# A change to a kernel

A Trainium2 kernel in raw Bass. Each change is traced through the code before it is run; then its result is given, and at the end why.

## The inputs

From the reference program:

~~~python
D_MODEL = 1024
BATCH = 1
SEQ = 256
DEPTH = 2
N_A_LAYERS = DEPTH // 2
N_B_LAYERS = DEPTH - N_A_LAYERS
NSA_HEADS = 16
NSA_KV_HEADS = 4
NSA_GROUP = NSA_HEADS // NSA_KV_HEADS
HEAD_DIM = 64
CMP_BLOCK = 32
CMP_STRIDE = 16
SEL_BLOCK = 64
SEL_TOP_N = 16
WINDOW = 512
PHI_HIDDEN = 256
NSA_Q_W = NSA_HEADS * HEAD_DIM
NSA_KV_W = NSA_KV_HEADS * HEAD_DIM
NSA_IN_W = NSA_Q_W + 6 * NSA_KV_W + 3 * NSA_HEADS
DIFF_HEADS = 8
DIFF_QK_DIM = 64
DIFF_V_DIM = 128
DIFF_Q_W = DIFF_HEADS * 2 * DIFF_QK_DIM
DIFF_V_W = DIFF_HEADS * DIFF_V_DIM
ROT_DIM = HEAD_DIM // 4
ROPE_THETA = 500000.0
FFN_DIM = 2752
CONV_WIDTH = 3
Q_BLOCK = 128
EPS = 1e-6
NEG = -1e30
FORCE = 1e4
kernel_name = "yoco_nsa_diffattn_convglu_trunk"
_drawn_inputs = setup_inputs
def setup_inputs(seed: int = 0) -> dict:
    key = jax.random.key(seed)
    ks = jax.random.split(key, 24)
    f32 = jnp.float32
    def nrm(k, shape, fan):
        return jax.random.normal(k, shape, f32) * (fan ** -0.5)
    def gain(k, shape):
        return 1.0 + 0.02 * jax.random.normal(k, shape, f32)
    NA, NB = N_A_LAYERS, N_B_LAYERS
    return {
        "x": jax.random.normal(ks[0], (BATCH, SEQ, D_MODEL), f32),
        "attn_norm_g": gain(ks[1], (DEPTH, D_MODEL)),
        "ffn_norm_g": gain(ks[2], (DEPTH, D_MODEL)),
        "nsa_w_in": nrm(ks[3], (NA, D_MODEL, NSA_IN_W), D_MODEL),
        "nsa_w_out": nrm(ks[4], (NA, NSA_Q_W, D_MODEL), NSA_Q_W),
        "nsa_phi_pe": 0.1 * jax.random.normal(ks[5], (NA, 2, CMP_BLOCK, HEAD_DIM), f32),
        "nsa_phi_w1": nrm(ks[6], (NA, 2, CMP_BLOCK * HEAD_DIM, PHI_HIDDEN), CMP_BLOCK * HEAD_DIM),
        "nsa_phi_b1": 0.02 * jax.random.normal(ks[7], (NA, 2, PHI_HIDDEN), f32),
        "nsa_phi_w2": nrm(ks[8], (NA, 2, PHI_HIDDEN, HEAD_DIM), PHI_HIDDEN),
        "kv_norm_g": gain(ks[9], (D_MODEL,)),
        "kv_w": nrm(ks[10], (D_MODEL, DIFF_Q_W + DIFF_V_W), D_MODEL),
        "diff_w_q": nrm(ks[11], (NB, D_MODEL, DIFF_Q_W), D_MODEL),
        "diff_lambda": 0.1 * jax.random.normal(ks[12], (NB, 4, DIFF_QK_DIM), f32),
        "diff_subln_g": gain(ks[13], (NB, DIFF_V_DIM)),
        "diff_w_out": nrm(ks[14], (NB, DIFF_V_W, D_MODEL), DIFF_V_W),
        "ffn_w_in": nrm(ks[15], (DEPTH, D_MODEL, 2 * FFN_DIM), D_MODEL),
        "ffn_conv_w": nrm(ks[16], (DEPTH, CONV_WIDTH, 2 * FFN_DIM), CONV_WIDTH),
        "ffn_conv_b": 0.02 * jax.random.normal(ks[17], (DEPTH, 2 * FFN_DIM), f32),
        "ffn_w_out": nrm(ks[18], (DEPTH, FFN_DIM, D_MODEL), FFN_DIM),
        "final_norm_g": gain(ks[19], (D_MODEL,)),
    }
def setup_inputs(seed=0):
    import zlib
    import numpy as np
    out = dict(_drawn_inputs(seed))
    spreads = {}
    factors = {'attn_norm_g': 3.997,
     'nsa_phi_b1': 5.357,
     'kv_norm_g': 4.29,
     'diff_subln_g': 22.225,
     'final_norm_g': 8.031,
     'ffn_norm_g': 2.855,
     'ffn_conv_b': 3.061}
    for name, (base, spread) in spreads.items():
        noise = np.random.default_rng([zlib.crc32(name.encode()), seed]).standard_normal(out[name].shape)
        drawn = base * np.exp(spread * noise) if base else spread * noise
        out[name] = jnp.asarray(drawn.astype(out[name].dtype))
    for name, factor in factors.items():
        out[name] = (out[name] * factor).astype(out[name].dtype)
    return out
~~~

## The kernel

This version passes the check below. Parts that the changes do not touch are left out, as marked.

~~~python
import math
from contextlib import ExitStack
import numpy as np
import concourse.bass as bass
from concourse import mybir
F32 = mybir.dt.float32
F32R = mybir.dt.float32r
BF16 = mybir.dt.bfloat16
I32 = mybir.dt.int32
ALU = mybir.AluOpType
ACT = mybir.ActivationFunctionType
AX = mybir.AxisListType
P = 128
D, S = 1024, 256
TT = S // P
KT = D // P
HEADS, KVH, GROUP, HD = 16, 4, 4, 64
CMP_BLOCK, CMP_STRIDE = 32, 16
NCMP = S // CMP_STRIDE - 1
CP = NCMP + 1
PHI = 256
DH, DV = 8, 128
ROT = HD // 4
# ... lines 24 to 39 left out
GROUPS = [("cmp", 2 * KV_W), ("q", 6 * HD), ("q", 5 * HD), ("q", 5 * HD + 3 * HEADS), ("k", 2 * KV_W), ("v", 2 * KV_W)]
Q_HEAD0 = [0, 0, 6, 11]
Q_HEADS = [0, 6, 5, 5]
NG = len(GROUPS)
W = 2048
NPRM = 8
OW = D + NPRM
C_A, N_A = 0, 2 * NG
C_WO, N_WO = C_A + N_A, 4
C_F0 = C_WO + N_WO
C_KV, N_KV = C_F0 + NJ, 8
# ... lines 51 to 57 stand in the diff
O_RM = O_W2 + 2 * 2 * P
O_LAM = O_RM + 8
O_COS = O_LAM + 4 * HD
O_SIN = O_COS + TT * ROT
O_CM = O_SIN + TT * ROT
O_CV = O_CM + TT * CP
O_B1 = O_CV + TT
NCOL = O_B1 + PHI
# ... lines 66 to 72 stand in the diff
proj_act proj_dve rope_t1 rope_t2 rope_done gate_z gate_e gate_e1 gates_ready
pair_T pair_act pair_dve blocks_ready zero phi_k_in phi_v_in
qT_bank qT_act qT_dve kT_bank kT_act kT_dve
hid_z hid_z2 hid_w hid_y hid_t hid_ready hidT_bank hidT_ready kcmp_bank kcmp_ready vcmp_bank vcmp_ready
cmp_scores cmp_masked cmp_max cmp_shift cmp_exp cmp_sum cmp_recip cmp_gate cmp_valid cmp_p cmpT_bank cmpT_ready
# ... lines 78 to 84 left out
def build(nc, a_x, a_cols, a_ident, a_mask, a_groups, a_phi, a_wo, a_ffn_in, a_ffn_out, a_kv, a_dq, a_do, a_final, a_out):
    with ExitStack() as ctx:
        def sb(name, shape, dt=F32):
            return ctx.enter_context(nc.sbuf_tensor(name, shape, dt))
        sem = {n: ctx.enter_context(nc.semaphore(n)) for n in SEMS}
        stage_full = [sem["stage0_full"], sem["stage1_full"]]
# ... lines 91 to 93 left out
        ident = sb("ident", [P, P])
        identb = sb("identb", [P, P], BF16)
        cmask = sb("cmask", [P, P], BF16)
        stage = sb("stage", [P, 2, W])
        stage_out = sb("stage_out", [P, 2, OW])
        phi_k1 = sb("phi_k1", [P, W])
# ... lines 100 to 110 left out
        keysT = sb("keysT", [P, 2048])
# ... lines 112 to 115 left out
        vals = sb("vals", [P, TT, 1024])
        arena = sb("arena", [P, 6144])
        stat = sb("stat", [P, 660])
        gates = sb("gates", [P, TT, HEADS, 3])
        rope_t = sb("rope_t", [P, 2, TT, 8, ROT])
        psA = ctx.enter_context(nc.psum_tensor("psA", [P, 4, 512], F32))
        psT = ctx.enter_context(nc.psum_tensor("psT", [P, 2, 512], F32))
# ... lines 123 to 128 stand in the diff
        blocks = arena[:, 3072:5120].rearrange("p (v m h i) -> p v m h i", v=2, m=CP, h=KVH)
        probs = arena[:, 0:2048].rearrange("p (s h t k) -> p s h t k", s=2, h=2, t=2)
        pT = arena[:, 2048:6144].rearrange("p (s t h q) -> p s t h q", s=2, t=4, h=4)
        aT = arena[:, 2048:3072].rearrange("p (s h b q) -> p s h b q", s=2, h=2, b=2)
        conv = arena[:, 0:1024].rearrange("p (s g q) -> p s g q", s=2, g=2)
        silu = arena[:, 1024:1536].rearrange("p (s q) -> p s q", s=2)
        prod = arena[:, 1536:2048].rearrange("p (s q) -> p s q", s=2)
        squares = arena[:, 2048:4096].rearrange("p (t c) -> p t c", t=TT)
        u_part = arena[:, 4096:4608].rearrange("p (g q) -> p g q", g=2)
        u_sum = arena[:, 4608:5120].rearrange("p (g q) -> p g q", g=2)
        kcT = rope_t[:, 1, 1, :, :].rearrange("p (e g) c -> p e g c", e=2)
        tokA_flat = tokA[:, :, :, :].rearrange("p t h d -> p (t h d)")
        tokB_flat = tokB[:, :, :, :].rearrange("p t h d -> p (t h d)")
# ... lines 142 to 151 stand in the diff
        o_tok = tokB_flat.rearrange("p (t h d) -> p t h d", t=TT, h=DH)
        final_g = tokA_flat[:, 0:D]
        vals_nsa = vals[:, :, 0:2 * KV_W].rearrange("p t (y g d) -> p t y g d", y=2, g=KVH)
# ... lines 155 to 182 left out
        w2 = cols[:, O_W2:O_RM].rearrange("p (v t d) -> p v t d", v=2, t=2)
        rowmask = cols[:, O_RM:O_LAM]
        b1 = cols[:, O_B1:NCOL]
        def gain(off, k):
            return cols[:, off + k:off + k + 1]
        def rsqrt(eng, m, t, out, step, before, done, fused=True):
# ... lines 189 to 212 left out
        def heads_rstd(eng, h0, nh, step, done, n=0, fused=True):
# ... lines 214 to 220 left out
            if fused:
                eng.scalar_tensor_tensor(ms_, t_, EPS / LAM_OUT ** 2, ms_, ALU.mult, ALU.add).then_inc(sem[step], 1)
                before += 3
            else:
                eng.tensor_scalar(t_, t_, EPS / LAM_OUT ** 2, None, ALU.mult).then_inc(sem[step], 1)
                eng.wait_ge(sem[step], before + 3)
                eng.tensor_tensor(ms_, ms_, t_, ALU.add).then_inc(sem[step], 1)
# ... lines 228 to 231 left out
        def scale_heads(eng, b, done):
            hs = slice(2 * b, 2 * b + 2)
            r_sub = rstd_sub.rearrange("p (t h) -> p t h", t=TT)
            eng.tensor_tensor(o_tok[:, :, hs, :], o_tok[:, :, hs, :], r_sub[:, :, hs].unsqueeze(3).to_broadcast([P, TT, 2, DV]),
                              ALU.mult).then_inc(sem[done], 1)
        block = ctx.enter_context(nc.Block())
        @block.sync
        def _(sp):
# ... lines 240 to 256 stand in the diff
                    for i in range(4):
                        sp.dma_start(stage[:, 0, i * w4 // 4:(i + 1) * w4 // 4], a_groups[0][i]).then_inc(
                            sem[("piece0_in", "piece1_in", "piece2_in", "stage0_full")[i]], 16)
                    for t in range(TT):
                        sp.dma_start(x[:, t, D // 2:D], a_x[1, t]).then_inc(sem["xr_in"], 16)
# ... lines 262 to 267 left out
                if s == 2:
                    sp.dma_start(cols[:, O_PE:NCOL], a_cols[:, O_PE:NCOL]).then_inc(sem["params_in"], 16)
                    sp.dma_start(cmask[:, :], a_mask).then_inc(sem["mask_in"], 16)
# ... lines 271 to 279 stand in the diff
            ffn_out = a_ffn_out.rearrange("l j p c -> (l j) p c")
            def load_ffn(layer, first):
                f0 = layer * NJ
                for j in range(2):
                    load_main(first + j, a_ffn_in[layer, j], W)
                    if layer:
                        sp.wait_ge(sem["out_lo"], f0 + j - 1)
                    sp.dma_start(stage_out[:, j, :], a_ffn_out[layer, j]).then_inc(stage_out_full[j], 16)
                with sp.Fori(f0, f0 + NJ - 3, 2) as n:
                    for b in range(2):
                        sp.wait_ge(sem["in_lo"], n + (first - f0 + b + 1))
# ... lines 291 to 296 stand in the diff
            for i in range(N_DO):
                load_main(C_DO + i, a_do[i], W)
            sp.wait_ge(sem["dk_bank"], 4)
            sp.dma_start(final_g, a_final).then_inc(sem["final_in"], 16)
            load_ffn(1, C_F1)
            for i, cs in enumerate(OUT_PIECES):
                sp.wait_ge(sem["out0_ready"], i + 1)
                sp.dma_start(a_out[0][:, cs], x[:, 0, cs]).then_inc(sem["stored"], 16)
            sp.wait_ge(sem["out1_ready"], 1)
            sp.dma_start(a_out[1][:, OUT_DVE], x[:, 1, OUT_DVE]).then_inc(sem["stored"], 16)
            sp.wait_ge(sem["stored"], 16 * (len(OUT_PIECES) + 1))
            sp.wait_ge(sem["stored1"], 16)
        @block.tensor
        def _(pe_):
            mm = pe_.matmul
# ... lines 312 to 316 left out
            def wait_chunk(s):
                pe_.wait_ge(sem["in_hi"], 2 * (s + 1))
                pe_.wait_ge(sem["in_lo"], s + 1)
# ... lines 320 to 348 left out
                            pe_.wait_ge(sem["in_lo" if k == 3 else "first_lo"], half + 1 if k == 3 else 3 * half + k + 1)
# ... lines 350 to 360 left out
            def out_part(s0, h_hi, h_lo, h_waits, per_chunk, c, t, ks):
# ... lines 362 to 365 left out
                for k in ks:
                    kk = 2 * c + k
                    for n in range(2):
                        cs = slice(k * D + n * 512, k * D + n * 512 + 512)
# ... lines 370 to 381 left out
            def ffn(layer, first):
# ... lines 383 to 385 left out
                def up(j, b, h_waits=None, halves=True):
                    slot = (first + b) % 2
                    pe_.wait_ge(sem["in_hi"], 2 * j + 2 * (first + 1))
                    pe_.wait_ge(sem["in_lo"], j + (first + 1))
                    for g in range(2):
                        for k in range(KT):
# ... lines 392 to 394 left out
                            cs = slice(k * 2 * P + g * P, k * 2 * P + g * P + P)
                            o = (psT, psO)[g][:, b, :]
                            if halves:
# ... lines 398 to 400 left out
                                for k2 in (k - 1, k):
                                    cs = slice(k2 * 2 * P + g * P, k2 * 2 * P + g * P + P)
# ... lines 403 to 410 left out
                def up_last():
                    slot = (first + 1) % 2
                    pe_.wait_ge(sem["in_hi"], 2 * (first + NJ))
                    pe_.wait_ge(sem["in_lo"], first + NJ)
                    pe_.wait_ge(sem["u_sum"], sums(NJ - 3) + 2)
                    for k in range(KT):
                        cs = slice(k * P, (k + 1) * P)
# ... lines 418 to 455 left out
            def q_transposes(banks):
                for i in banks:
                    if i < 2:
                        pe_.wait_ge(sem["pair_act"], 4)
                        pe_.wait_ge(sem["pair_dve"], 4)
                    if i >= 4:
                        pe_.wait_ge(sem["qT_act"], i // 2 - 1)
                        pe_.wait_ge(sem["qT_dve"], i // 2 - 1)
                    src = tokB if i % 2 else tokA
                    for mi in range(2):
                        m = 2 * (i // 2) + mi
                        for t in range(TT):
                            last = pe_.transpose(free_banks[i % 4][:, (mi * TT + t) * P:(mi * TT + t + 1) * P],
                                                 src[:, t, 2 * m:2 * m + 2, :].rearrange("p h d -> p (h d)"), ident[:, :])
                    last.then_inc(sem["qT_bank"], 1)
# ... lines 471 to 473 left out
            def x_rest():
                pe_.wait_ge(sem["xr_in"], 16 * TT)
                for t in range(TT):
                    xT_part(x, t, range(KT // 2, KT))
            warm_up(4)
            for t in range(TT):
# ... lines 480 to 491 stand in the diff
                    for v in range(2):
                        for pr in range(2):
                            for t in range(TT):
                                last = pe_.transpose(psT[:, v, (pr * TT + t) * P:(pr * TT + t + 1) * P],
# ... lines 496 to 504 stand in the diff
                pe_.wait_ge(sem["qT_dve"], 4)
                for y in range(2):
                    for t in range(TT):
                        last = pe_.transpose(psT[:, pr, (y * TT + t) * P:(y * TT + t + 1) * P],
                                             k_tok[:, t, 4 * y + 2 * pr:4 * y + 2 * pr + 2, :].rearrange("p h d -> p (h d)"), ident[:, :])
# ... lines 510 to 513 left out
            def nsa_scores(u):
                g, t, m2 = UNITS[u]
                m, nk = 2 * g + m2, (t + 1) * P
                if u < 2:
                    pe_.wait_ge(sem["proj_act"], NG - 1 + u)
                    pe_.wait_ge(sem["proj_dve"], NG - 1 + u)
                else:
                    pe_.wait_ge(sem["negmax"], u - 1)
                    pe_.wait_ge(sem["probs"], 4 * (u - 1))
                pe_.wait_ge(sem[("kT_act", "kT_dve")[g % 2]], 2 * (g // 2 + 1))
                for y in range(2):
                    for e in range(2):
                        rows = slice(e * 64, e * 64 + 64)
                        k0 = g * 512 + y * S
                        mm(psA[:, 2 * (u % 2) + e, y * S:y * S + nk], qrT[rows, m, t * P:(t + 1) * P], keysT[rows, k0:k0 + nk],
                           start=y == 0, stop=False)
                for e in range(2):
                    bank = psA[:, 2 * (u % 2) + e, :].rearrange("p (y k) -> p y k", y=2)
                    last = mm(bank[:, :, t * P:nk], identb[:, :], cmask2, start=False, stop=True)
                last.then_inc(sem["scores"], 1)
            def nsa_transpose(u):
                nb = UNITS[u][1] + 1
                pe_.wait_ge(sem["scaled_p"], 4 * (u + 1))
                if u >= 1:
                    pe_.wait_ge(sem["pT_act"], u)
                    pe_.wait_ge(sem["pT_dve"], u)
                for e in range(2):
                    for y in range(2):
                        for b in range(nb):
                            i = y * nb + b
                            last = pe_.transpose(psT[:, e, i * P:(i + 1) * P], probs[:, u % 2, e, y, b * P:(b + 1) * P], ident[:, :])
                last.then_inc(sem["pT_bank"], 1)
# ... lines 546 to 563 left out
                    last.then_inc(sem["oT_bank"], 1)
            def cmp_scores():
                for t in range(TT):
                    for m in range(KT):
# ... lines 568 to 604 stand in the diff
                              hidTv[:, c, g, :, :].rearrange("p r c -> p (r c)"),
# ... lines 606 to 625 stand in the diff
                nsa_transpose(u)
                if u == 4:
                    pe_.wait_ge(sem["cmpT_ready"], 1)
                    nsa_pv(0, 1)
# ... lines 630 to 674 left out
                    pe_.wait_ge(sem["proj_act"], NG + 3 + u)
                    pe_.wait_ge(sem["proj_dve"], NG + 3 + u)
# ... lines 677 to 691 left out
                    pe_.wait_ge(sem["proj_act"], NG + g - 1)
                    pe_.wait_ge(sem["proj_dve"], NG + g - 1)
# ... lines 694 to 696 left out
                    pe_.wait_ge(sem["proj_act"], NG + 4)
                    pe_.wait_ge(sem["proj_dve"], NG + 4)
# ... lines 699 to 764 left out
        def _(act):
# ... lines 766 to 817 left out
            def ffn(layer, first, normalise):
# ... lines 819 to 831 left out
                def step(j, b, split_next=True, split_wout=True, halves=True):
# ... lines 833 to 835 left out
                    for g in range(2):
                        if g == 1:
                            act.wait_ge(sem["in_used"], j + (first + 1))
                        src = (psT, psO)[g][:, b, 0:S]
                        if halves:
                            act.activation(u_part[:, g, :], (psT, psO)[g][:, b, S:2 * S], ACT.Copy).then_inc(sem["u_part"], 1)
                            src = u_sum[:, g, :]
# ... lines 843 to 858 left out
                def last_steps():
# ... lines 860 to 882 left out
                    for h, done in enumerate(("last_hi", "out_hi")):
                        cs = slice(h * D // 2, (h + 1) * D // 2)
# ... lines 885 to 920 left out
            for c in range(N_A):
                if c % 2 and c < N_A - 1:
                    g = c // 2
                    kind, width = GROUPS[g]
# ... lines 925 to 927 left out
                    for t in range(TT):
# ... lines 929 to 932 left out
                        if kind == "q":
                            nh, h0 = Q_HEADS[g], Q_HEAD0[g]
                            if g == 3:
                                act.activation(gz[:, t, :], bank[:, nh * HD:width], ACT.Copy, scale=r).then_inc(sem["gate_z"], 1)
# ... lines 937 to 940 left out
                    last.then_inc(sem["proj_act"], 1)
                    if g == 3:
                        act.wait_ge(sem["gate_z"], 2)
                        act.activation(gz, gz, ACT.Exp, scale=-1.0).then_inc(sem["gate_e"], 1)
                if c + 2 < N_A:
                    split(c + 2)
                if c == 3:
                    for v in range(2):
                        act.wait_ge(sem["pair_T"], v + 1)
                        for r in range(2):
                            act.activation(pairs[r * 64:r * 64 + 64, v, 0:KVH:2, :].rearrange("p h (t u) -> p h t u", t=TT),
                                           psT[0:64, v, :].rearrange("p (h t r u) -> p r h t u", h=2, t=TT, r=2)[:, r],
                                           ACT.Copy).then_inc(sem["pair_act"], 1)
                if c in (9, 10):
# ... lines 955 to 960 stand in the diff
                    act.activation(keysT[e * 64:e * 64 + 64, 2 * pr * 512:(2 * pr + 1) * 512], psT[0:64, pr, :],
                                   ACT.Copy).then_inc(sem["kT_act"], 1)
            act.wait_ge(sem["in_used"], N_A)
            act.activation(vals_nsa[:, 1, :, :, :].rearrange("p y g d -> p (y g d)"), psA[:, 3, :], ACT.Copy, scale=rstd[:, 1:2]).then_inc(sem["proj_act"], 1)
            def exps(u, t, pre, waits_free, banks=None):
                nk = (t + 1) * P
                banks = psA[:, 2 * (u % 2):2 * (u % 2) + 2, :] if banks is None else banks
                act.wait_ge(sem[pre + "negmax"], u + 1)
                waits_free(u)
                for e in range(2):
                    for y in range(2):
                        act.activation(probs[:, u % 2, e, y, 0:nk], banks[:, e, y * S:y * S + nk], ACT.Exp,
                                       bias=nmx[:, u, 2 * e + y:2 * e + y + 1],
                                       accum_out=den[:, u, 2 * e + y:2 * e + y + 1]).then_inc(sem[pre + "probs"], 1)
            def free_nsa(u):
# ... lines 976 to 978 left out
            def nsa_rest(u):
                t, m2 = (u // 2) % 2, u % 2
                nb = t + 1
                act.wait_ge(sem["pT_bank"], u + 1)
                if u >= 4 and m2 == 0:
                    act.wait_ge(sem["oT_bank"], u // 2 - 1)
                act.activation(pT[:, (u // 2) % 2, 0:2 * nb, 2 * m2, :], psT[:, 0, 0:2 * nb * P].rearrange("p (i q) -> p i q", q=P),
                               ACT.Copy).then_inc(sem["pT_act"], 1)
            def oT_hi(w):
                g, t = w // TT, w % TT
                act.wait_ge(sem["oT_bank"], w + 1)
                act.activation(hB_hi[:, 2 * g:2 * g + 2, t * P:(t + 1) * P], psO[:, w % 2, 0:S].rearrange("p (m q) -> p m q", m=2),
                               ACT.Copy).then_inc(sem["oT_hi"], 2)
            def copy_vcmp(rs):
# ... lines 993 to 1025 stand in the diff
                    oT_hi(0)
                if u + 2 < NU:
                    exps(u + 2, ((u + 2) // 2) % 2, "", free_nsa)
                if u >= 5 and u % 2 == 1:
# ... lines 1030 to 1043 left out
            for c in range(12):
                g = c // 2
                if c % 2:
                    act.wait_ge(sem["in_used"], C_KV + c + 1)
                    for t in range(TT):
                        bank = psA[:, 2 * (g % 2) + t, :]
                        r = rstd[:, t:t + 1]
                        if g < 4:
                            dst = tokA if g < 2 else tokB
# ... lines 1053 to 1056 left out
                    last.then_inc(sem["proj_act"], 1)
# ... lines 1058 to 1089 left out
            def heads_hi(b):
                act.wait_ge(sem["oT2_bank"], b + 1)
                act.activation(hB_hi[:, 2 * b:2 * b + 2, :].rearrange("p m q -> p (m q)"), free_banks[b], ACT.Copy,
                               scale=gain(O_SG, 0)).then_inc(sem["oT_hi"], 1)
# ... lines 1094 to 1116 left out
        def _(dve):
            sub = ALU.subtract
            def split(s, halves=(0, 1)):
                n, w = stage_of(s), width_of(s)
                for h in halves:
                    cs = slice(h * w // 2, (h + 1) * w // 2)
# ... lines 1123 to 1125 left out
                        last.then_inc(sem["in_lo"], 1)
            def split_piece(s, i):
                cs = slice(i * width_of(0) // 4, (i + 1) * width_of(0) // 4)
                dve.wait_ge(sem["in_hi" if i % 2 else "first_hi"], 2 * s + i // 2 + 1)
                dve.tensor_tensor(win_lo[:, s, cs], stage[:, s, cs], win_hi[:, s, cs].bitcast(F32), sub).then_inc(
                    sem["in_lo" if i == 3 else "first_lo"], 1)
# ... lines 1132 to 1197 left out
            def ffn(layer, first, normalise):
# ... lines 1199 to 1205 left out
                        last.then_inc(sem["in_lo"], 1)
# ... lines 1207 to 1241 left out
                def last_steps():
# ... lines 1243 to 1266 left out
                    for h, (ready, count) in enumerate((("last_hi", layer + 1), ("out_hi", f0 + NJ))):
                        cs = slice(h * D // 2, (h + 1) * D // 2)
# ... lines 1269 to 1299 left out
            dve.memset(blocks[:, :, :, :, NCMP:CP], 0.0).then_inc(sem["zero"], 1)
            for c in range(N_A):
                g = c // 2
                kind, width = GROUPS[g]
# ... lines 1304 to 1306 left out
                        dve.wait_ge(sem["params_in"], 16)
                    if kind == "q":
                        nh, h0 = Q_HEADS[g], Q_HEAD0[g]
                        dve.wait_ge(sem["proj_act"], g + 1)
                        for t in range(TT):
                            last = dve.tensor_copy(tokB[:, t, h0:h0 + nh, ROT:HD], tokA[:, t, h0:h0 + nh, ROT:HD])
                        last.then_inc(sem["proj_dve"], 1)
                    elif kind == "k":
                        dve.wait_ge(sem["proj_act"], g + 1)
                        dve.sem_inc(sem["proj_dve"], 1)
                    else:
                        dve.sem_inc(sem["proj_dve"], 1)
# ... lines 1319 to 1330 left out
                if c in (6, 8):
                    dve.wait_ge(sem["pair_act"], 4)
                    dve.wait_ge(sem["pair_dve"], 4)
                    for v in (c // 2 - 3,):
                        for mh in range(2):
                            src = pairs[:, v, :, 8 * mh:8 * mh + 8 * NCMP].rearrange("p h (i m) -> p m h i", m=8)
                            for h in range(KVH):
                                last = dve.tensor_tensor(blocks[:, v, 8 * mh:8 * mh + 8, h, 0:NCMP], src[:, :, h, :],
                                                  pe[:, v, 8 * mh:8 * mh + 8].unsqueeze(2).to_broadcast([P, 8, NCMP]), ALU.add)
                            last.then_inc(sem["blocks_ready"], 1)
                if c == 7:
                    dve.wait_ge(sem["gate_e"], 1)
# ... lines 1343 to 1352 stand in the diff
                    dve.tensor_copy(keysT[e * 64:e * 64 + 64, (2 * pr + 1) * 512:(2 * pr + 2) * 512], psT[64:128, pr, :]).then_inc(sem["kT_dve"], 1)
            dve.wait_ge(sem["in_used"], N_A)
            dve.wait_ge(sem["rstd"], 1)
            dve.tensor_scalar(vals_nsa[:, 0, :, :, :].rearrange("p y g d -> p (y g d)"), psA[:, 2, :], rstd[:, 0:1], None, ALU.mult).then_inc(sem["proj_dve"], 1)
            lam_in = cols[:, O_LAM:O_COS].rearrange("p (a b d) -> p a b d", a=2, b=2)
            dve.tensor_tensor(rope_t[:, 0, :, 0:4, :].rearrange("p a h r -> p a (h r)"), lam_in[:, :, 0, :], lam_in[:, :, 1, :], ALU.mult).then_inc(sem["lam_prod"], 1)
            dve.wait_ge(sem["lam_prod"], 1)
            dve.tensor_reduce(lam2, rope_t[:, 0, :, 0:4, :].rearrange("p a h r -> p a (h r)"), AX.X, ALU.add).then_inc(sem["lam_sum"], 2)
            dve.memset(kcT, 0.0).then_inc(sem["zero"], 1)
            def maxima(u, t, pre, banks=None):
                nk = (t + 1) * P
                banks = psA[:, 2 * (u % 2):2 * (u % 2) + 2, :] if banks is None else banks
                dve.wait_ge(sem[pre + "scores"], u + 1)
                dve.tensor_reduce(nmx[:, u, :], banks.rearrange("p e (y k) -> p (e y) k", y=2)[:, :, 0:nk],
                                  AX.X, ALU.max, negate=True).then_inc(sem[pre + "negmax"], 1)
# ... lines 1368 to 1378 left out
            def scale_probs(u):
                g, t, m2 = u // 4, (u // 2) % 2, u % 2
                reciprocals(u, "")
                h0 = 2 * (2 * g + m2)
                dve.tensor_tensor(fac[:, u, :].rearrange("p (e y) -> p e y", e=2), rec[:, u, :].rearrange("p (e y) -> p e y", e=2),
                                  gates[:, t, h0:h0 + 2, 1:3], ALU.mult).then_inc(sem["factor"], 1)
                dve.wait_ge(sem["factor"], u + 1)
                for e in range(2):
                    for y in range(2):
                        pr_ = probs[:, u % 2, e, y, 0:(t + 1) * P]
                        dve.tensor_scalar(pr_, pr_, fac[:, u, 2 * e + y:2 * e + y + 1], None, ALU.mult).then_inc(sem["scaled_p"], 1)
            def copy_pT(u):
                m2, nb = u % 2, (u // 2) % 2 + 1
                dve.wait_ge(sem["pT_bank"], u + 1)
# ... lines 1393 to 1420 stand in the diff
            dve.tensor_tensor(cmp_s, psO[:, 0, :].rearrange("p (t h c) -> p t h c", t=TT, h=HEADS), mk, ALU.add).then_inc(sem["cmp_masked"], 1)
            dve.wait_ge(sem["cmp_masked"], 1)
# ... lines 1423 to 1431 stand in the diff
            dve.reciprocal(crec, csum).then_inc(sem["cmp_recip"], 1)
            dve.wait_ge(sem["cmp_recip"], 1)
# ... lines 1434 to 1441 stand in the diff
            for u in range(4, NU):
                if u < NU - 2:
                    maxima(u + 2, ((u + 2) // 2) % 2, "")
                if u < NU - 1:
                    scale_probs(u + 1)
# ... lines 1447 to 1471 left out
            for c in range(12):
                g = c // 2
                if c % 2:
                    dve.wait_ge(sem["in_used"], C_KV + c + 1)
                    if g < 4:
                        dst = tokA if g < 2 else tokB
                        dve.wait_ge(sem["proj_act"], NG + g + 1)
                        dve.sem_inc(sem["proj_dve"], 1)
# ... lines 1480 to 1483 left out
                        dve.tensor_scalar(vals[:, 0, (g - 4) * 512:(g - 3) * 512], psA[:, 2 * (g % 2), :], rstd[:, 0:1], None, ALU.mult).then_inc(sem["proj_dve"], 1)
# ... lines 1485 to 1580 left out
    last = fin[..., full:].transpose(0, 2, 1, 3, 4).reshape(2, 1, P, KT * P)
# ... lines 1582 to 1585 left out
    last = taps[..., full:].transpose(0, 2, 3, 1).reshape(2, 1, P, 4)
# ... lines 1587 to 1590 left out
    w2 = i["nsa_phi_w2"][0].reshape(2, 2, P, 1, HD)
    w2 = np.broadcast_to(w2, (2, 2, P, 2, HD)).transpose(2, 0, 1, 3, 4).reshape(P, -1)
# ... lines 1593 to 1604 left out
    b1 = np.repeat(i["nsa_phi_b1"][0], P // 2, axis=0)
# ... lines 1606 to 1627 left out
~~~

## The check

Each version is built for the chip and then run in the instruction-level simulator with its race detector on. The run must end, and the outputs must be finite and agree with the reference within bounds. A version can fail by a data race, a semaphore race, a deadlock, NaN or inf, wrong values, a read of memory that it has not written, or a refusal by the build. The simulator fills memory that was never written with NaN and refuses most reads of bytes that still belong to an earlier tile. The race detector takes semaphore waits and drains, with what follows from them, as order. Queue order serves between TensorE's matmuls and transposes, except in the row-tile case below; on another engine it does not order a compute instruction's write after an earlier compute instruction's read, whatever the distance. It also counts as data races, when nothing orders them, two engines on one PSUM bank and 32-partition quadrant, reads included; two matmuls from different row tiles of one tiling mode into one bank and quadrant; and two Pool instructions in which different Q7 cores both read or both write the same 16 partitions, the cores being counted from each operand's start partition. A wait on an engine's compute instruction covers its earlier compute instructions. Most reads of SBUF or PSUM bytes last written under another tensor's name are refused, padding included.

## Change 1, to the kernel above

~~~diff
--- before.py
+++ after.py
@@ -51,7 +51,6 @@
 C_DQ, N_DQ = C_KV + N_KV, 4
 C_DO, N_DO = C_DQ + N_DQ, 4
 C_F1 = C_DO + N_DO
-N_PHI = 2
 O_AG, O_FG, O_KG, O_SG = 0, 2 * KT, 4 * KT, 5 * KT
 O_PE = O_SG + 1
 O_W2 = O_PE + 2 * CP
@@ -66,7 +65,7 @@
 def width_of(s):
     return 4 * GROUPS[s // 2][1] if s < N_A else W
 def stage_of(s):
-    return s if s < C_WO else s + N_PHI
+    return s
 SEMS = """x0_in x1_in xr_in piece0_in piece1_in piece2_in first_hi first_lo gains_in params_in ident_in mask_in identb_ready final_in stage0_full stage1_full stage_out0_full stage_out1_full phi_used
 in_hi in_lo in_used out_hi last_hi out_lo out_used conv_params
 newton norm_step xT_bank xT_hi xT_lo square mean_sq eps_ready mean0 root rstd rstd_t scaled_dve scaled_act y_ready
@@ -123,6 +122,8 @@
         psO = ctx.enter_context(nc.psum_tensor("psO", [P, 2, 512], F32))
         free_banks = [psT[:, 0], psT[:, 1], psO[:, 0], psO[:, 1]]
         phi_v1 = stage_out[:, :, :].rearrange("p b c -> p (b c)")[:, 0:W]
+        phi_k0 = keysT[:, :]
+        phi_v0 = vals[:, :, :].rearrange("p t c -> p (t c)")
         kvc = arena[:, 0:1024].rearrange("p (t c) -> p t c", t=TT)
         k_tok = arena[:, 1024:2048].rearrange("p (t h d) -> p t h d", t=TT, d=HD)
         pairs = arena[:, 2048:3072].rearrange("p (v h u) -> p v h u", v=2, h=KVH)
@@ -142,10 +143,10 @@
         cmp_s = tokA_flat[:, 0:512].rearrange("p (t h c) -> p t h c", t=TT, h=HEADS)
         cmp_p = tokA_flat[:, 512:1024].rearrange("p (t h c) -> p t h c", t=TT, h=HEADS)
         cmp_pT = tokA_flat[:, 1024:1536].rearrange("p (t b q) -> p t b q", t=TT, b=2)
-        hid = tokA_flat[:, 0:PHI]
-        hid_a = tokA_flat[:, 512:512 + PHI]
-        hid_b = tokA_flat[:, 1024:1024 + PHI]
-        hidT = tokA_flat[:, 1536:1664].rearrange("p (t c) -> p t c", t=2)
+        hid = arena[:, 5120:5120 + PHI]
+        hid_a = arena[:, 5376:5376 + PHI]
+        hid_b = arena[:, 5632:5632 + PHI]
+        hidT = arena[:, 5888:6016].rearrange("p (t c) -> p t c", t=2)
         hidTv = arena[:, 3072:4096].rearrange("p (t g r c) -> p t g r c", t=2, g=KVH, r=8)
         vcmp = tokB_flat[:, 0:HEADS * HD].rearrange("p (h d) -> p h d", h=HEADS)
         xs = tokB_flat.rearrange("p (t c) -> p t c", t=TT)
@@ -240,17 +241,10 @@
             sp.dma_start(ident[:, :], a_ident).then_inc(sem["ident_in"], 16)
             for t in range(TT):
                 sp.dma_start(x[:, t, 0:D // 2], a_x[0, t]).then_inc(sem[f"x{t}_in"], 16)
-            def load(n, dst, src, prev_s, prev_phi):
-                if prev_s is not None:
-                    sp.wait_ge(sem["in_lo"], prev_s + 1)
-                if prev_phi is not None:
-                    sp.wait_ge(sem["phi_used"], prev_phi + 1)
-                sp.dma_start(dst, src).then_inc(stage_full[n % 2], 16)
             def load_main(s, src, width):
-                n = stage_of(s)
-                prev_phi = n - 2 - N_A if C_WO <= s < C_WO + 2 else None
-                prev_s = s - 2 if s >= 2 and prev_phi is None else None
-                load(n, stage[:, n % 2, 0:width], src, prev_s, prev_phi)
+                if s >= 2:
+                    sp.wait_ge(sem["in_lo"], s - 1)
+                sp.dma_start(stage[:, s % 2, 0:width], src).then_inc(stage_full[s % 2], 16)
             for s in range(N_A):
                 w4 = width_of(s)
                 if s == 0:
@@ -271,9 +265,9 @@
                 if 3 <= s < 11:
                     i = s - 3
                     cs = slice(i % 4 * 512, (i % 4 + 1) * 512)
-                    sp.dma_start((phi_k1, phi_v1)[i // 4][:, cs], a_phi[1 + 2 * (i // 4)][:, cs]).then_inc(sem[("phi_k_in", "phi_v_in")[i // 4]], 16)
-            for i in range(N_PHI):
-                load(N_A + i, stage[:, i % 2, 0:W], a_phi[2 * i], N_A - 2 + i, None)
+                    half = 1 - i // 4
+                    sp.dma_start((phi_k0, phi_k1)[half][:, cs], a_phi[half][:, cs]).then_inc(sem["phi_k_in"], 16)
+                    sp.dma_start((phi_v0, phi_v1)[half][:, cs], a_phi[2 + half][:, cs]).then_inc(sem["phi_v_in"], 16)
             for i in range(N_WO):
                 load_main(C_WO + i, a_wo[i], W)
             ffn_in = a_ffn_in.rearrange("l j p c -> (l j) p c")
@@ -291,6 +285,7 @@
                         sp.dma_start(stage[:, b, :], ffn_in[2 + b:][n]).then_inc(stage_full[b], 16)
                         sp.wait_ge(sem["out_lo"], n + (b + 1))
                         sp.dma_start(stage_out[:, b, :], ffn_out[2 + b:][n]).then_inc(stage_out_full[b], 16)
+            sp.wait_ge(sem["phi_used"], 1)
             load_ffn(0, C_F0)
             for i in range(N_KV + N_DQ):
                 load_main(C_KV + i, a_dq[i - 4] if 4 <= i < 8 else a_kv[i if i < 4 else i - N_DQ], W)
@@ -480,12 +475,31 @@
                 pe_.wait_ge(sem[f"x{t}_in"], 16)
                 xT_part(x, t, range(KT // 2))
             warm_up(6)
+            def phi_products():
+                pe_.wait_ge(sem["blocks_ready"], 4)
+                pe_.wait_ge(sem["phi_k_in"], 128)
+                pe_.wait_ge(sem["phi_v_in"], 128)
+                for m in range(CP):
+                    for v, pieces in enumerate(((phi_k0, phi_k1), (phi_v0, phi_v1))):
+                        last = mm(psO[v * 64:v * 64 + 64, 0, 0:PHI], blocks[:, v, m, :, :].rearrange("p h i -> p (h i)"),
+                                  pieces[m // 8][:, m % 8 * PHI:(m % 8 + 1) * PHI], start=m == 0, stop=m == CP - 1)
+                last.then_inc(sem["phi_used"], 1)
+            def hid_T():
+                pe_.wait_ge(sem["hid_ready"], 1)
+                pe_.wait_ge(sem["proj_act"], 5)
+                pe_.wait_ge(sem["proj_dve"], 5)
+                for c in range(2):
+                    last = pe_.transpose(psA[:, 0, 0:256].rearrange("p (v c x) -> p c v x", v=2, c=2)[:, c], hid[:, c * P:(c + 1) * P], ident[:, :])
+                last.then_inc(sem["hidT_bank"], 1)
+            def last_transposes():
+                q_transposes(range(4, 8))
+                hid_T()
             for g, (_, width) in enumerate(GROUPS):
                 if g >= 2:
                     pe_.wait_ge(sem["proj_act"], g - 1)
                     pe_.wait_ge(sem["proj_dve"], g - 1)
                 project(2 * g, hA_hi, hA_lo, [psA[:, 2 * (g % 2) + t, 0:width] for t in range(TT)], width, 4,
-                        0 if g == 0 else None, (lambda: q_transposes(range(4, 8))) if g == 5 else None, x_rest if g == 0 else None)
+                        0 if g == 0 else None, last_transposes if g == 5 else None, x_rest if g == 0 else None)
                 if g == 1:
                     pe_.wait_ge(sem["proj_act"], 1)
                     perm = ident[:, :].rearrange("p (u r) -> p r u", r=2)
@@ -496,9 +510,12 @@
                                                      kvc[:, t, v * KV_W + pr * P:v * KV_W + (pr + 1) * P], perm)
                         last.then_inc(sem["pair_T"], 1)
                 if g == 4:
+                    phi_products()
                     pe_.wait_ge(sem["proj_act"], 4)
                     pe_.wait_ge(sem["rope_done"], 3)
-                    q_transposes(range(4))
+                    q_transposes(range(2))
+                    pe_.wait_ge(sem["hid_z"], 1)
+                    q_transposes(range(2, 4))
             pe_.wait_ge(sem["rope_done"], 4)
             for pr in range(2):
                 pe_.wait_ge(sem["qT_act"], 4)
@@ -568,37 +585,22 @@
                         last = mm(psO[:, 0, t * S + m * 2 * CP:t * S + (m + 1) * 2 * CP].rearrange("p (e c) -> p e c", e=2),
                                   qT[:, m, t * P:(t + 1) * P], kcT[:, :, m // 2, :], start=True, stop=True)
                 last.then_inc(sem["cmp_scores"], 1)
-            def phi_half(half, w_k, w_v):
-                for m in range(8):
-                    mg = 8 * half + m
-                    for v, w in enumerate((w_k, w_v)):
-                        last = mm(psO[v * 64:v * 64 + 64, 0, 0:PHI], blocks[:, v, mg, :, :].rearrange("p h i -> p (h i)"),
-                                  w[:, m * PHI:(m + 1) * PHI], start=half == 1 and m == 0, stop=half == 0 and m == 7)
-                        if half == 0 and m == 7:
-                            last.then_inc(sem["phi_used"], 1)
-            pe_.wait_ge(sem["blocks_ready"], 4)
-            pe_.wait_ge(sem["phi_k_in"], 64)
-            pe_.wait_ge(sem["phi_v_in"], 64)
-            phi_half(1, phi_k1, phi_v1)
-            nsa_scores(0)
-            nsa_scores(1)
-            for v in range(2):
-                pe_.wait_ge(stage_full[v], 16 * ((N_A + v) // 2 + 1))
-            phi_half(0, stage[:, 0, :], stage[:, 1, :])
-            nsa_transpose(0)
-            nsa_scores(2)
-            nsa_transpose(1)
-            pe_.wait_ge(sem["hid_ready"], 1)
-            for c in range(2):
-                last = pe_.transpose(psO[:, 1, 0:256].rearrange("p (v c x) -> p c v x", v=2, c=2)[:, c], hid[:, c * P:(c + 1) * P], ident[:, :])
-            last.then_inc(sem["hidT_bank"], 1)
-            nsa_scores(3)
+            def cmp_T():
+                pe_.wait_ge(sem["cmp_p"], 1)
+                pe_.wait_ge(sem["vcmp_ready"], 8)
+                for t in range(TT):
+                    for b in range(2):
+                        last = pe_.transpose(psO[:, 1, (2 * t + b) * P:(2 * t + b + 1) * P],
+                                             cmp_p[:, t, 8 * b:8 * b + 8, :].rearrange("p h c -> p (h c)"), ident[:, :])
+                last.then_inc(sem["cmpT_bank"], 1)
             pe_.wait_ge(sem["params_in"], 16)
             pe_.wait_ge(sem["hidT_ready"], 1)
             for c in range(2):
-                last = mm(psO[:, 0, 0:64], w2[:, 0, c, :], hidT[:, c, :], start=c == 0, stop=c == 1)
+                last = mm(psA[:, 1, 0:64], w2[:, 0, c, :], hidT[:, c, :], start=c == 0, stop=c == 1)
             last.then_inc(sem["kcmp_bank"], 1)
             pe_.wait_ge(sem["hidT_ready"], 2)
+            pe_.wait_ge(sem["qT_act"], 4)
+            pe_.wait_ge(sem["qT_dve"], 4)
             for g in range(KVH):
                 for c in range(2):
                     last = mm(psO[:, 1, g * HD:(g + 1) * HD],
@@ -606,20 +608,20 @@
                               w2[:, 1, c, 0:HD], start=c == 0, stop=c == 1)
             last.then_inc(sem["vcmp_bank"], 1)
             pe_.wait_ge(sem["kcmp_ready"], 2)
+            nsa_scores(0)
+            nsa_scores(1)
             cmp_scores()
-            nsa_scores(4)
-            nsa_transpose(2)
+            nsa_transpose(0)
+            nsa_scores(2)
+            nsa_transpose(1)
+            nsa_scores(3)
             pe_.wait_ge(sem["cmp_masked"], 1)
             nsa_pv(0, 0)
+            nsa_transpose(2)
+            nsa_scores(4)
+            cmp_T()
+            nsa_transpose(3)
             nsa_scores(5)
-            nsa_transpose(3)
-            pe_.wait_ge(sem["cmp_p"], 1)
-            pe_.wait_ge(sem["vcmp_ready"], 8)
-            for t in range(TT):
-                for b in range(2):
-                    last = pe_.transpose(psO[:, 1, (2 * t + b) * P:(2 * t + b + 1) * P],
-                                         cmp_p[:, t, 8 * b:8 * b + 8, :].rearrange("p h c -> p (h c)"), ident[:, :])
-            last.then_inc(sem["cmpT_bank"], 1)
             for u in range(4, len(UNITS)):
                 if u + 2 < len(UNITS):
                     nsa_scores(u + 2)
@@ -955,6 +957,15 @@
                     for i in range(4 * (c - 9), 4 * (c - 9) + 4, 2):
                         act.wait_ge(sem["qT_bank"], i + 1)
                         act.activation(qT[:, i:i + 2, :].rearrange("p m q -> p (m q)"), free_banks[i % 4], ACT.Copy).then_inc(sem["qT_act"], 1)
+                if c == 9:
+                    act.wait_ge(sem["hid_y"], 1)
+                    act.activation(hid_b, hid_a, ACT.Tanh, scale=math.sqrt(2 / math.pi)).then_inc(sem["hid_t"], 1)
+                if c == 10:
+                    act.wait_ge(sem["hidT_bank"], 1)
+                    act.activation(hidT.rearrange("p t c -> p (t c)"), psA[:, 0, 0:128], ACT.Copy, scale=0.5).then_inc(sem["hidT_ready"], 1)
+                    act.activation(hidTv.rearrange("p t g r c -> p (t g) r c"),
+                                   psA[:, 0, 128:256].rearrange("p (x c) -> p x c", c=CP).unsqueeze(2).to_broadcast([P, 2 * KVH, 8, CP]),
+                                   ACT.Copy, scale=0.5).then_inc(sem["hidT_ready"], 1)
             for pr in range(2):
                 act.wait_ge(sem["kT_bank"], pr + 1)
                 for e in range(2):
@@ -993,33 +1004,25 @@
                 for r in rs:
                     act.activation(vcmp[:, r:HEADS:8, :], psO[:, 1, 0:KVH * HD].rearrange("p (g d) -> p g d", g=KVH)[:, r // 4:KVH:2], ACT.Copy,
                                    scale=rowmask[:, r:r + 1]).then_inc(sem["vcmp_ready"], 1)
+            act.wait_ge(sem["vcmp_bank"], 1)
+            copy_vcmp(range(2))
             exps(0, 0, "", free_nsa)
+            copy_vcmp(range(2, 4))
             exps(1, 0, "", free_nsa)
             nsa_rest(0)
-            act.wait_ge(sem["hid_y"], 1)
-            act.activation(hid_b, hid_a, ACT.Tanh, scale=math.sqrt(2 / math.pi)).then_inc(sem["hid_t"], 1)
-            nsa_rest(1)
-            act.wait_ge(sem["hidT_bank"], 1)
-            act.activation(hidT.rearrange("p t c -> p (t c)"), psO[:, 1, 0:128], ACT.Copy, scale=0.5).then_inc(sem["hidT_ready"], 1)
-            act.activation(hidTv.rearrange("p t g r c -> p (t g) r c"),
-                           psO[:, 1, 128:256].rearrange("p (x c) -> p x c", c=CP).unsqueeze(2).to_broadcast([P, 2 * KVH, 8, CP]),
-                           ACT.Copy, scale=0.5).then_inc(sem["hidT_ready"], 1)
-            exps(2, 1, "", free_nsa)
-            act.wait_ge(sem["vcmp_bank"], 1)
-            act.wait_ge(sem["params_in"], 16)
-            copy_vcmp(range(2))
-            exps(3, 1, "", free_nsa)
-            copy_vcmp(range(2, 4))
-            nsa_rest(2)
             act.wait_ge(sem["cmp_shift"], 1)
             act.activation(cmp_p, cmp_s, ACT.Exp, scale=SCALE).then_inc(sem["cmp_exp"], 1)
+            exps(2, 1, "", free_nsa)
             copy_vcmp(range(4, 6))
+            nsa_rest(1)
+            copy_vcmp(range(6, 8))
+            exps(3, 1, "", free_nsa)
+            nsa_rest(2)
             exps(4, 0, "", free_nsa)
-            copy_vcmp(range(6, 8))
+            act.wait_ge(sem["cmpT_bank"], 1)
+            act.activation(cmp_pT.rearrange("p t b q -> p (t b q)"), psO[:, 1, :], ACT.Copy).then_inc(sem["cmpT_ready"], 1)
             nsa_rest(3)
             exps(5, 0, "", free_nsa)
-            act.wait_ge(sem["cmpT_bank"], 1)
-            act.activation(cmp_pT.rearrange("p t b q -> p (t b q)"), psO[:, 1, :], ACT.Copy).then_inc(sem["cmpT_ready"], 1)
             for u in range(4, NU):
                 nsa_rest(u)
                 if u == 4:
@@ -1343,10 +1346,22 @@
                     dve.tensor_scalar(gz, gz, 1.0, None, ALU.add).then_inc(sem["gate_e1"], 1)
                     dve.wait_ge(sem["gate_e1"], 1)
                     dve.reciprocal(gates[:, :, :, :].rearrange("p t h c -> p t (h c)"), gz).then_inc(sem["gates_ready"], 1)
+                if c == 9:
+                    dve.wait_ge(sem["phi_used"], 1)
+                    dve.tensor_tensor(hid, psO[:, 0, 0:PHI], b1, ALU.add).then_inc(sem["hid_z"], 1)
+                    dve.wait_ge(sem["hid_z"], 1)
+                    dve.tensor_tensor(hid_a, hid, hid, ALU.mult).then_inc(sem["hid_z2"], 1)
+                    dve.wait_ge(sem["hid_z2"], 1)
+                    dve.tensor_scalar(hid_b, hid_a, 0.044715, 1.0, ALU.mult, ALU.add).then_inc(sem["hid_w"], 1)
+                    dve.wait_ge(sem["hid_w"], 1)
+                    dve.tensor_tensor(hid_a, hid_b, hid, ALU.mult).then_inc(sem["hid_y"], 1)
                 if c in (9, 10):
                     for i in range(4 * (c - 9) + 1, 4 * (c - 9) + 5, 2):
                         dve.wait_ge(sem["qT_bank"], i + 1)
                         dve.tensor_scalar(qrT[:, i - 1:i + 1, :].rearrange("p m q -> p (m q)"), free_banks[i % 4], SCALE, None, ALU.mult).then_inc(sem["qT_dve"], 1)
+                if c == 9:
+                    dve.wait_ge(sem["hid_t"], 1)
+                    dve.scalar_tensor_tensor(hid, hid_b, 1.0, hid, ALU.add, ALU.mult).then_inc(sem["hid_ready"], 1)
             for pr in range(2):
                 dve.wait_ge(sem["kT_bank"], pr + 1)
                 for e in range(2):
@@ -1393,28 +1408,12 @@
                 if u >= 4 and m2 == 0:
                     dve.wait_ge(sem["oT_bank"], u // 2 - 1)
                 dve.tensor_copy(pT[:, (u // 2) % 2, 0:2 * nb, 2 * m2 + 1, :], psT[:, 1, 0:2 * nb * P].rearrange("p (i q) -> p i q", q=P)).then_inc(sem["pT_dve"], 1)
+            dve.wait_ge(sem["kcmp_bank"], 1)
+            for e in range(2):
+                dve.tensor_copy(kcT[e * 64:e * 64 + 64, e, :, :].rearrange("p g c -> p (g c)"), psA[e * 64:e * 64 + 64, 1, 0:64]).then_inc(sem["kcmp_ready"], 1)
             maxima(0, 0, "")
             maxima(1, 0, "")
             scale_probs(0)
-            scale_probs(1)
-            dve.wait_ge(sem["phi_used"], N_PHI)
-            dve.tensor_tensor(hid, psO[:, 0, 0:PHI], b1, ALU.add).then_inc(sem["hid_z"], 1)
-            dve.wait_ge(sem["hid_z"], 1)
-            dve.tensor_tensor(hid_a, hid, hid, ALU.mult).then_inc(sem["hid_z2"], 1)
-            dve.wait_ge(sem["hid_z2"], 1)
-            dve.tensor_scalar(hid_b, hid_a, 0.044715, 1.0, ALU.mult, ALU.add).then_inc(sem["hid_w"], 1)
-            dve.wait_ge(sem["hid_w"], 1)
-            dve.tensor_tensor(hid_a, hid_b, hid, ALU.mult).then_inc(sem["hid_y"], 1)
-            copy_pT(0)
-            dve.wait_ge(sem["hid_t"], 1)
-            dve.scalar_tensor_tensor(hid, hid_b, 1.0, hid, ALU.add, ALU.mult).then_inc(sem["hid_ready"], 1)
-            copy_pT(1)
-            maxima(2, 1, "")
-            dve.wait_ge(sem["kcmp_bank"], 1)
-            for e in range(2):
-                dve.tensor_copy(kcT[e * 64:e * 64 + 64, e, :, :].rearrange("p g c -> p (g c)"), psO[e * 64:e * 64 + 64, 0, 0:64]).then_inc(sem["kcmp_ready"], 1)
-            maxima(3, 1, "")
-            scale_probs(2)
             bc = [P, TT, HEADS, CP]
             dve.wait_ge(sem["cmp_scores"], 1)
             mk = cols[:, O_CM:O_CM + TT * CP].rearrange("p (t c) -> p t c", t=TT).unsqueeze(2).to_broadcast(bc)
@@ -1423,9 +1422,9 @@
             dve.tensor_reduce(cmx, cmp_s, AX.X, ALU.max).then_inc(sem["cmp_max"], 1)
             dve.wait_ge(sem["cmp_max"], 1)
             dve.tensor_tensor(cmp_s, cmp_s, cmx.unsqueeze(3).to_broadcast(bc), sub).then_inc(sem["cmp_shift"], 1)
-            copy_pT(2)
-            maxima(4, 0, "")
-            scale_probs(3)
+            scale_probs(1)
+            copy_pT(0)
+            maxima(2, 1, "")
             dve.wait_ge(sem["cmp_exp"], 1)
             dve.tensor_reduce(csum, cmp_p, AX.X, ALU.add).then_inc(sem["cmp_sum"], 1)
             dve.wait_ge(sem["cmp_sum"], 1)
@@ -1434,8 +1433,14 @@
             dve.tensor_tensor(cfac, crec, gates[:, :, :, 0], ALU.mult).then_inc(sem["cmp_gate"], 1)
             dve.wait_ge(sem["cmp_gate"], 1)
             dve.tensor_tensor(cfac, cfac, cols[:, O_CV:O_CV + TT].unsqueeze(2).to_broadcast([P, TT, HEADS]), ALU.mult).then_inc(sem["cmp_valid"], 1)
+            copy_pT(1)
+            maxima(3, 1, "")
+            scale_probs(2)
             dve.wait_ge(sem["cmp_valid"], 1)
             dve.tensor_tensor(cmp_p, cmp_p, cfac.unsqueeze(3).to_broadcast(bc), ALU.mult).then_inc(sem["cmp_p"], 1)
+            copy_pT(2)
+            maxima(4, 0, "")
+            scale_probs(3)
             copy_pT(3)
             maxima(5, 0, "")
             scale_probs(4)
~~~

### Trace

1. Hunks in diff order.
- `N_PHI` is removed and `stage_of(s)` returns `s`.
- Views `phi_k0` on `keysT` and `phi_v0` on `vals` are added. `hid`, `hid_a`, `hid_b`, `hidT` move from `tokA` to arena 5120..6015.
- SP: `load_main` waits `in_lo` ≥ s-1. Phi pieces go to four 2048-wide buffers on `phi_k_in`/`phi_v_in`. `phi_used` is waited on before `load_ffn(0, ...)`.
- PE: `phi_products` (psO bank 0) and `hid_T` (psA bank 0) move into the projections. kcmp uses psA bank 1, vcmp uses psO bank 1. Unit order changes.
- ACT: tanh goes to c==9, hidT copies to c==10. vcmp copies, exps and cmp_pT are reordered.
- DVE: the hid chain goes to c==9. The kcT copies now come ahead of `maxima(0)`, and the compressed softmax moves earlier.

2. Are the phi pieces right? For s=3..10, i=0..7. i=0..3 gives half=1 and i=4..7 gives half=0, columns 0, 512, 1024, 1536. Each semaphore gets 8*16=128, and PE waits 128 on both. The old code had k in `a_phi[0]`,`[1]` and v in `[2]`,`[3]`; `a_phi[half]` and `a_phi[2 + half]` agree. m=0 uses piece 0 columns 0..255, m=7 columns 1792..2047, m=15 piece 1 at the same end. `vals` flattened is 2*1024=2048. Closed.

3. Can keysT or vals be overwritten too early? keysT copies wait for `kT_bank`, issued by PE after `phi_products`. The vals copies wait `in_used` ≥ 12, whose last increment is in group 5. Both waits cover the phi matmuls. The stage_out reload waits `phi_used` ≥ 1, carried by the last matmul. Closed.

4. Staging counts: s=12 waits `in_lo` ≥ 11, so chunk 10 has left slot 0. Removing two loads takes one fill from each slot, and `stage_of` drops by two to match. Uses of `stage_of` in the ffn lines are left out.

5. psO bank 0 is `free_banks[2]`. v=0 writes partitions 0-63, v=1 64-127, each with `start` only at m=0. The Trainium skill's PSUM page keeps accumulation groups in different quadrants independent. DVE reads the bank and increments `hid_z`; PE waits `hid_z` before transposes 2 and 3. Closed.

6. Does c==9 deadlock? PE needs `blocks_ready` 4, from DVE at c=6 and c=8, then issues `phi_used`. DVE runs to `hid_y`, waits `qT_bank` 2 and 4, then `hid_t`. ACT waits `qT_bank` 1 and 3, then `hid_y`. PE gives 2, sees `hid_z`, gives 4. DVE finishes `hid_ready`. At c=10 transposes 4..7 need qT counts 1 and 2, already there; then hid_T runs and ACT takes `hidT_bank`. No cycle.

7. psA bank 0 in `hid_T`: group 4 used banks 0 and 1, and `proj_act`/`proj_dve` ≥ 5 release them. Group 5 uses 2 and 3. kcmp into bank 1 is after that; scores(0) into 0 and 1 follows `hidT_ready` 2 and `kcmp_ready` 2. Scores(1) waits for 6 on both projection counters. Closed.

8. Arena: blocks end at 5120, so hid begins outside them. hidTv at 3072..4095 overwrites blocks only after `hidT_bank`, which covers the phi reads. pT slot 0 holds only t=0 units, two blocks: 2048..3071. pT slot 1 (4096..6143) is first written for u=2, after `pT_bank` 3, which PE issues after the kcmp and vcmp products. Some uses of the other arena views are left out.

9. vcmp writes psO bank 1 after `qT_act` and `qT_dve` 4. ACT's rowmask read lost its own `params_in` wait, but `vcmp_bank` follows PE's `params_in` wait. `cmp_T` waits `vcmp_ready` 8: pairs 0-2, 2-4, 4-6, 6-8 give 8. Closed.

10. Unit order. T0 needs scaled_p 4; scores2 needs negmax 1 and probs 4; T1 needs scaled_p 8 and pT 1. cmp_scores is issued before T0, so DVE reaches `cmp_shift` and ACT `cmp_exp` before exps 2. DVE maxima(2) precedes its `cmp_exp` wait. scores3 needs probs 8. T2 needs scaled_p 12 after maxima(3), which has scores 4. scores4, cmp_p, cmp_T, T3 (16), scores5 (probs 16) follow. ACT exps 4 gets negmax 5 from maxima(4), before ACT waits `cmpT_bank`. No cycle in the printed lines; the inner waits of `nsa_pv` and `free_nsa` are left out.

11. kcT on DVE: `dve.memset(kcT, 0.0).then_inc(sem["zero"], 1)` writes all of `rope_t[:, 1, 1]`. The next printed DVE instructions to execute are now `dve.wait_ge(sem["kcmp_bank"], 1)` and `dve.tensor_copy(kcT[e * 64:e * 64 + 64, e, :, :]...)`, which write part of the same bytes. Does anything order the two writes? `kcmp_bank` comes from PE after `hidT_ready` 1, which ACT issues at c==10. PE's earlier waits are `kT_bank`-side ones, `rope_done`, `qT_*` and `params_in`. No printed wait on that path depends on the memset, which DVE issues after `lam_sum`. `proj_dve` 6 is before the memset and only waited in scores(1), later. No wait on `zero` is printed here; lines 1368 to 1378 sit between two function definitions.

12. Did the old code order them? There, DVE waited `hid_z`, `hid_z2` and `hid_w`, its own later instructions, before the kcT copies. A wait on those covers the earlier memset. That block moved to c==9, ahead of the memset, and the cover went with it. PE can reach kcmp while DVE is still in the memset. The Trainium skill's VectorE page warns that DRAIN is no data-visibility fence between dependent ops without a semaphore. It speaks of read-after-write; it does not say that two adjacent writes are ordered. The check counts waits and drains as order, and queue order between compute instructions only for TensorE's matmuls and transposes, except in the row-tile case.

13. The rest of the DVE chain: `hid_a` is rewritten after `hid_w`, `hid` after `hid_t`, `cmp_p` after `cmp_valid`, and `cfac` after `cmp_gate`. All close.

14. Weighing: values, counts and progress close on the printed lines. The one open place is the write after write on `kcT` between the memset and the copy, neighbours on VectorE with no wait covering the first. It stands on every schedule if the detector judges same-engine writes by waits. The forecast is a data race there, with real uncertainty about whether queue order is accepted for two writes.

Verdict before the run: it fails with a data race (chance of passing: 46 in 100).

### Result

The version failed with a data race.

~~~text
RaceCondition: Single-core race (core 0)
WRITE(rope_t) without proper synchronization with prior op WRITE(rope_t) which is DVE instruction #98, but this WRITE is only synchronized with DVE instructions through #96.
Prior Instruction I-4294 : DVE Memset out=[dt.float32@rope_t_set+384:[[512, 128], [1, 128]]] mode=Const constant=0  update:S[zero]++1
Current Instruction I-4297 : DVE TensorCopy wait:S[kcmp_bank]>=1 out=[dt.float32@rope_t_set+384:[[512, 64], [1, 64]]] in=[dt.float32@psA_set+512:[[2048, 64], [1, 64]]]  update:S[kcmp_ready]++1
~~~

## Trying a fix

Steps 11 and 12 found this: memset #98 (I-4294) and copy I-4297 both write `kcT`; the `lam_prod` wait covers only through #96. Issued before the `lam_prod` product, the memset is covered by that existing wait, without relying on the `zero` total in left-out lines.

~~~diff
--- before.py
+++ after.py
@@ -1371,8 +1371,8 @@
             dve.tensor_scalar(vals_nsa[:, 0, :, :, :].rearrange("p y g d -> p (y g d)"), psA[:, 2, :], rstd[:, 0:1], None, ALU.mult).then_inc(sem["proj_dve"], 1)
             lam_in = cols[:, O_LAM:O_COS].rearrange("p (a b d) -> p a b d", a=2, b=2)
+            dve.memset(kcT, 0.0).then_inc(sem["zero"], 1)
             dve.tensor_tensor(rope_t[:, 0, :, 0:4, :].rearrange("p a h r -> p a (h r)"), lam_in[:, :, 0, :], lam_in[:, :, 1, :], ALU.mult).then_inc(sem["lam_prod"], 1)
             dve.wait_ge(sem["lam_prod"], 1)
             dve.tensor_reduce(lam2, rope_t[:, 0, :, 0:4, :].rearrange("p a h r -> p a (h r)"), AX.X, ALU.add).then_inc(sem["lam_sum"], 2)
-            dve.memset(kcT, 0.0).then_inc(sem["zero"], 1)
             def maxima(u, t, pre, banks=None):
                 nk = (t + 1) * P
~~~

The wait on `lam_prod` now covers the memset before either copy, and the number and order of `zero` increments stay the same. The earlier rope work on those bytes should be covered by `kT_bank`, which the tensor engine raises after `rope_done` 4. The product writes the other half of `rope_t`. The risk is a second race among the moved blocks, or in left-out lines, that this one hid. Chance of passing: 77 in 100.

The patched version passed the check.

The run confirms that the `lam_prod` wait covers the memset before the copies; it was not a chip run. The patch cures the fault: the order is real, without a new wait, and nothing of the change is given up. The forecast's "The product writes the other half of `rope_t`" says too much: it writes 128 of that half's 256 columns.

## Why change 1 failed

The check's section states the rule: waits and drains order, a wait on an engine's compute instruction covers its earlier compute instructions, and queue order serves only between TensorE's matmuls and transposes, except in the row-tile case. Before the change, the memset was covered by the hid waits and also by the `factor` waits of `scale_probs(0)` and `scale_probs(1)`. Chip harm is unclear: the Trainium skill's VectorE page reports stale same-engine reads after writes, and this is a pair of writes.

The trace in hindsight. The forecast was right, and steps 11 and 12 decided it.

Step 11's list of PE's earlier waits is loose and incomplete. PE raises `kT_bank`, and no printed line of PE waits on it. The list also leaves out `blocks_ready`, `hid_z`, `hid_ready` and the projection counters. The counts of these that DVE raises for PE before kcmp all come before the memset, so the conclusion stands.

Step 12 is incomplete where it says that the cover went with the hid block. The `factor` waits covered the memset too, and that cover was lost because the copies moved ahead of `scale_probs(0)`. The old wait on `kcmp_bank` covered it as well, since PE waited on `negmax` for `nsa_scores(2)` before kcmp; that was lost when kcmp moved ahead of the scores.

The first result settles step 14's doubt whether queue order serves for two VectorE writes: it does not for this check. Steps 4, 8 and 10 leaned partly on left-out lines, the ffn uses, some uses of the other arena views, and the inner waits of `nsa_pv` and `free_nsa`, and said so. The patched version passed, so none of these hid a second fault that the check finds.

To carry over. When waits, or the instructions around them, are moved, look at each pair of accesses to the same bytes, at least one of them a write, on one engine other than TensorE. List which earlier accesses the old waits covered, directly or through another engine, and check that a wait or a drain that implies the first access's completion still stands before the second.
